# Two-layer transformer with attention, gated recurrence and Fourier token mixing

A Trainium2 kernel in Tile, and a series of changes to it. Each change is traced through the code, then its result is given.

The kernel runs two layers over 256 context tokens and 1024 image tokens, holding activations transposed in eight 128-channel tiles. Each layer normalises into `hh` and `hl`, a high and a low part for three-term matmuls in `mm3`, and then runs attention, a gated recurrence and a Fourier mixer. Their operands and results pass through DRAM buffers such as `dq`, `dg` and `dmix`, and `out_proj` and `ffn` add into `xT`. Wide tiles share the 26 slots of tag `s5`, weight slabs rotate through the tags `raw`, `wh` and `wl`, and each PSUM tag has two buffers. Tile derives the semaphores from the tile accesses and gives slots in the order of first writes.

## The inputs

The reference program's inputs, by name, type and shape:

~~~text
x: float32 [1, 1024, 1024]
c: float32 [1, 1024]
ctx: float32 [1, 256, 1024]
c_ctx: float32 [1024]
w_ada: float32 [2, 1024, 6144]
b_ada: float32 [2, 6144]
w_in: float32 [2, 1024, 2304]
w_four: float32 [2, 256, 256]
q_norm: float32 [2, 64]
k_norm: float32 [2, 64]
hg_lb_logits: float32 [2, 2, 256]
hg_norm: float32 [2, 64]
w_out: float32 [2, 1024, 1024]
w_gate: float32 [2, 1024, 2816]
w_up: float32 [2, 1024, 2816]
w_down: float32 [2, 2816, 1024]
final_norm: float32 [1024]
~~~

## The kernel

This version passes the check below. Parts that the changes do not touch are left out, as marked.

~~~python
from contextlib import ExitStack
import numpy as np
import concourse.bass as bass
import concourse.tile as tile
from concourse import mybir
from concourse._compat import with_exitstack
F32 = mybir.dt.float32
F32R = mybir.dt.float32r
U8 = mybir.dt.uint8
AF = mybir.ActivationFunctionType
ALU = mybir.AluOpType
AX = mybir.AxisListType
PSUM = bass.MemoryType.PSUM
P = 128
D = 1024
KD = 8
S = 1024
CTX = 256
T = S + CTX
DEPTH = 2
DFF = 2816
NFF = DFF // P
EPS = 1e-6
OFF_Q, OFF_K, OFF_V, OFF_FF, OFF_FB, OFF_I, OFF_HQ, OFF_G = 256, 768, 896, 1024, 1280, 1536, 1792, 2048
LEVELS = (64, 32, 16, 8, 4, 2, 1)
def _round12(a):
    b = np.ascontiguousarray(a, np.float32).view(np.uint32).astype(np.uint64)
    b = (b + 0x7FF + ((b >> 12) & 1)) & 0xFFFFF000
    return b.astype(np.uint32).view(np.float32)
def _constants():
    c = {}
    c["ident"] = np.eye(P, dtype=np.float32)
    blk = np.zeros((P, P), np.float32)
    blk[:64, :64] = 1
    blk[64:, 64:] = 1
    c["blk"] = blk
    pm = np.zeros((P, P), np.float32)
    for o in range(P):
        h, a, half, i = o // 64, (o // 32) % 2, (o // 16) % 2, o % 16
        src = h * 64 + a * 32 + (1 - half) * 16 + i
        pm[src, o] = -1.0 if half == 0 else 1.0
    c["perm"] = pm
    n = np.arange(S)
    row = (n // 64).astype(np.float32)
    col = (n % 64).astype(np.float32)
    freqs = (np.float32(10000.0) ** (-np.arange(0, 32, 2, dtype=np.float32) / np.float32(32))).astype(np.float32)
    ang = np.zeros((P, S), np.float32)
    for d in range(P):
        a, i = (d // 32) % 2, d % 16
        ang[d] = (row if a == 0 else col) * freqs[i]
    c["cos"] = np.cos(ang).astype(np.float32)
    c["sin"] = np.sin(ang).astype(np.float32)
    m = np.arange(64)
    th = 2 * np.pi * (np.outer(m, m) % 64) / 64
    for nm, f in (("cd", np.cos), ("sd", np.sin)):
        b = np.zeros((P, P), np.float64)
        b[:64, :64] = f(th)
        b[64:, 64:] = f(th)
        c[nm] = b.astype(np.float32)
    n1 = np.arange(256)
    dft = np.zeros((4, P, 2, 4, 256), np.float32)
    for k2 in range(4):
        th = 2 * np.pi * (np.outer(n1, 4 * np.arange(256) + k2) % 1024) / 1024
        for f, (fn, sg) in enumerate(((np.cos, 1.0), (np.sin, -1.0))):
            full = (sg * fn(th)).astype(np.float32)
            hi = _round12(full)
            lo = _round12(full - hi)
            for part, v in ((0, hi), (1, lo)):
                dft[2 * f + part, :, :, k2, :] = v.reshape(2, P, 256).transpose(1, 0, 2)
    c["dft"] = dft
    s = np.arange(P)[:, None]
    t = np.arange(P)[None, :]
    masks = []
    for mm in LEVELS[1:]:
        masks.append((s // (2 * mm) == t // (2 * mm)) & (s // mm != t // mm))
    masks.append(s == t)
    c["masks"] = np.ascontiguousarray(np.stack(masks, 1)).astype(np.int32)
    return c
NS5 = 26
RAWB = 3
WB = 2
TB = 4
BB = 12
CHUNKS = ((0, 256), (256, 512), (768, 512))
class Kern:
    def __init__(self, ctx, tc, I, C, out, dbg=None, stop=99):
        self.tc, self.nc, self.I, self.C, self.out = tc, tc.nc, I, C, out
        self.dbg = dbg or {}
        self.stop = stop
        E = ctx.enter_context
        self.cst = E(tc.tile_pool(name="cst", bufs=1))
        self.s5 = E(tc.tile_pool(name="s5", bufs=NS5))
        self.wp = E(tc.tile_pool(name="wp", bufs=3))
        self.tp = E(tc.tile_pool(name="tp", bufs=3))
        self.sp = E(tc.tile_pool(name="sp", bufs=4))
        self.pp = E(tc.tile_pool(name="pp", bufs=2, space=PSUM))
        self.dr = E(tc.tile_pool(name="dr", bufs=1, space=bass.MemoryType.DRAM))
        self.n = 0
    def five(self, name, dt=F32, shape=(P, T)):
        return self.s5.tile(list(shape), dt, tag="s5", name=name)
    def t2(self, name, dt=F32, tag="t2", bufs=TB):
        return self.tp.tile([P, 512], dt, tag=tag, name=name, bufs=bufs)
    def ps(self, tag, name, shape=(P, 512), dt=F32):
        return self.pp.tile(list(shape), dt, tag=tag, name=name)
    def split(self, src, hi, lo):
        self.nc.scalar.copy(out=hi, in_=src)
        self.nc.vector.tensor_tensor(out=lo, in0=src, in1=hi, op=ALU.subtract)
    def mm3(self, out, terms):
        n = len(terms)
        for i, (lh, ll, rh, rl) in enumerate(terms):
            self.nc.tensor.matmul(out, lh, rh, start=(i == 0), stop=False)
            self.nc.tensor.matmul(out, lh, rl, start=False, stop=False)
            self.nc.tensor.matmul(out, ll, rh, start=False, stop=(i == n - 1))
    def dump(self, name, ap):
        if name in self.dbg:
            self.nc.sync.dma_start(out=self.dbg[name], in_=ap)
    def exp_ln_set(self, after=None):
        nc = self.nc
        load = mybir.InstLoadActFuncSet(name=nc.get_next_instruction_name(), engine=mybir.EngineType.Activation,
                                        act_func_set_id=6, ins=[], outs=[])
        with self.tc.issue_after(after) if after is not None else ExitStack():
            nc.scalar.add_instruction(load)
        return load
    def consts(self):
        nc, C, I = self.nc, self.C, self.I
        self.c = {}
        for nm in ("ident", "blk"):
            self.c[nm] = self.cst.tile(list(C[nm].shape), F32, name="c_" + nm)
            nc.sync.dma_start(out=self.c[nm], in_=C[nm])
        self.c["masks"] = self.cst.tile([P, 7, P], U8, name="c_masks")
        mi = self.five("mi", mybir.dt.int32, (P, 7, P))
        nc.sync.dma_start(out=mi, in_=C["masks"])
        nc.vector.tensor_copy(out=self.c["masks"], in_=mi)
        ones = self.cst.tile([P, P], F32, name="ones")
        nc.vector.memset(ones, 1.0)
        self.c["ones"] = ones
        eps = self.cst.tile([P, 1], F32, name="eps")
        nc.vector.memset(eps, EPS)
        self.eps = eps
        rows = self.t2("rows")[:, 0:P]
        nc.vector.memset(rows, 0.0)
        nc.sync.dma_start(out=rows[0:8], in_=I["c"].rearrange("o (k p) -> (o k) p", p=P))
        nc.sync.dma_start(out=rows[8:16], in_=I["c_ctx"].rearrange("(k p) -> k p", p=P))
        nc.sync.dma_start(out=rows[16:24], in_=I["hg_lb_logits"].rearrange("a b (j p) -> (a b j) p", p=P))
        nc.sync.dma_start(out=rows[24:120], in_=I["b_ada"].rearrange("l (m p) -> (l m) p", p=P))
        for i, nm in enumerate(("q_norm", "k_norm", "hg_norm")):
            for h in range(2):
                nc.sync.dma_start(out=rows[120 + 2 * i:122 + 2 * i, 64 * h:64 * h + 64], in_=I[nm])
        self.last_silu = nc.scalar.activation(out=rows[0:16], in_=rows[0:16], func=AF.Silu).ins
        ptr = self.ps("mx", "ptr")
        nc.tensor.transpose(ptr[:, 0:P], rows, self.c["ident"])
        colv = self.cst.tile([P, P], F32, name="colv")
        nc.vector.tensor_copy(out=colv, in_=ptr[:, 0:P])
        self.colv = colv
        sc32 = self.cst.tile([P, KD, 32], F32, name="sc32")
        nc.vector.memset(sc32, 0.0)
        nc.vector.tensor_copy(out=sc32[:, :, 0:2], in_=colv[:, 0:16].rearrange("p (v k) -> p k v", v=2))
        self.sc32 = sc32
    def lower_bounds(self):
        nc = self.nc
        lg = self.colv[:, 16:24].rearrange("p (a b j) -> p a b j", a=2, b=2)
        self.lb = self.cst.tile([P, 2, 2], F32, name="lb")
        self.om = self.cst.tile([P, 2, 2], F32, name="om")
        self.lnom = self.cst.tile([P, 2, 2], F32, name="lnom")
        mxv = self.cst.tile([P, 2, 2], F32, name="lbmx")
        e = self.cst.tile([P, 2, 2, 2], F32, name="lbe")
        z = self.cst.tile([P, 2, 2, 2], F32, name="lbz")
        sm = self.cst.tile([P, 2, 2], F32, name="lbs")
        v = nc.vector
        v.tensor_tensor(out=mxv, in0=lg[:, :, 0], in1=lg[:, :, 1], op=ALU.max)
        for b in range(2):
            v.tensor_tensor(out=z[:, :, b], in0=lg[:, :, b], in1=mxv, op=ALU.subtract)
        nc.scalar.activation(out=e, in_=z, func=AF.Exp)
        v.tensor_tensor(out=sm, in0=e[:, :, 0], in1=e[:, :, 1], op=ALU.add)
        v.reciprocal(out=mxv, in_=sm)
        v.tensor_tensor(out=self.lb, in0=e[:, :, 1], in1=mxv, op=ALU.mult)
        v.tensor_tensor(out=self.om, in0=e[:, :, 0], in1=mxv, op=ALU.mult)
        nc.scalar.activation(out=sm, in_=sm, func=AF.Ln)
        v.tensor_tensor(out=self.lnom, in0=z[:, :, 0], in1=sm, op=ALU.subtract)
    def gain(self, nm, l):
        r = {"q_norm": 120, "k_norm": 122, "hg_norm": 124}[nm] + l
        return self.colv[:, r:r + 1]
    def ada(self, l, thirds=(0, 1, 2)):
        nc = self.nc
        if thirds[0] == 0:
            self.mod[l] = self.cst.tile([P, 6, KD, 2], F32, name=f"mod{l}")
        for a in thirds:
            acc = self.ps("pv", f"ada{l}_{a}")
            for k in range(KD):
                for h in range(2):
                    w = self.wp.tile([P, 1024], F32, tag="raw", name=f"wa{l}_{a}_{k}_{h}", bufs=RAWB)
                    c0 = a * 2048 + h * 1024
                    nc.sync.dma_start(out=w, in_=self.I["w_ada"][l, k * P:(k + 1) * P, c0:c0 + 1024])
                    for g in range(2):
                        q = 2 * h + g
                        nc.tensor.matmul(acc[32 * q:32 * q + 32], self.sc32[:, k, :], w[:, g * 512:(g + 1) * 512],
                                         start=(k == 0), stop=(k == KD - 1))
            rowsb = self.t2(f"adar{l}_{a}")
            nc.scalar.copy(out=rowsb, in_=acc)
            pt = self.ps("mx", f"adat{l}_{a}")
            for b in range(4):
                nc.tensor.transpose(pt[:, b * P:(b + 1) * P], rowsb[:, b * P:(b + 1) * P], self.c["ident"])
            src = pt.rearrange("p (b q r) -> p q b r", b=4, q=4)
            dst = self.mod[l].rearrange("p v (hh b) s -> p (v hh) b s", b=4)[:, 4 * a:4 * a + 4]
            bia = self.colv[:, 24 + 48 * l + 16 * a:24 + 48 * l + 16 * a + 16].rearrange("p (q b) -> p q b", b=4)
            for s in range(2):
                nc.vector.tensor_tensor(out=dst[:, :, :, s], in0=src[:, :, :, s], in1=bia, op=ALU.add)
            for vec in (1, 4):
                lo, hi = 2 * a, 2 * a + 2
                if lo <= vec < hi:
                    nc.vector.tensor_scalar(out=self.mod[l][:, vec], in0=self.mod[l][:, vec], scalar1=1.0, scalar2=None, op0=ALU.add)
    def rstd(self, ss, n, width, name):
        r = self.t2(name, tag="rstd", bufs=2)
        self.nc.scalar.activation(out=r[:, :n], in_=ss[:, :n], func=AF.Ln, scale=1.0 / width, bias=self.eps)
        self.nc.scalar.activation(out=r[:, :n], in_=r[:, :n], func=AF.Exp, scale=-0.5)
        return r
    def modulate(self, src, d, s, l, vsc, vsh, hi, lo):
        nc = self.nc
        n = src.shape[-1]
        sc, sh = self.mod[l][:, vsc, d, s:s + 1], self.mod[l][:, vsh, d, s:s + 1]
        h = self.t2("hf")[:, :n]
        nc.vector.tensor_scalar(out=h, in0=src, scalar1=sc, scalar2=sh, op0=ALU.mult, op1=ALU.add)
        nc.scalar.copy(out=hi, in_=h)
        nc.vector.tensor_tensor(out=lo, in0=h, in1=hi, op=ALU.subtract)
    def new_h(self, tag):
        self.hh = [self.five(f"{tag}hh{d}", F32R) for d in range(KD)]
        self.hl = [self.five(f"{tag}hl{d}", F32R) for d in range(KD)]
    def first_norm(self):
        nc, I = self.nc, self.I
        self.new_h("a0")
        for ci, (c0, n) in enumerate(CHUNKS):
            xs = []
            for t in range(n // P):
                tok = c0 + t * P
                xt = self.five(f"xt{tok}", shape=(P, D))
                src = I["ctx"][0, tok:tok + P] if ci == 0 else I["x"][0, tok - CTX:tok - CTX + P]
                nc.sync.dma_start(out=xt, in_=src)
                ss = self.sp.tile([P, 1], F32, name="fss")
                junk = self.five(f"junk{tok}", shape=(P, D))
                nc.scalar.activation(out=junk, in_=xt, func=AF.Square, accum_out=ss)
                nc.scalar.activation(out=ss, in_=ss, func=AF.Ln, scale=1.0 / D, bias=self.eps)
                nc.scalar.activation(out=ss, in_=ss, func=AF.Exp, scale=-0.5)
                nc.vector.tensor_scalar(out=xt, in0=xt, scalar1=ss, scalar2=None, op0=ALU.mult)
                xs.append(xt)
            for d in range(KD):
                pt = self.ps("mm", f"xtp{ci}_{d}")
                for t, xt in enumerate(xs):
                    nc.tensor.transpose(pt[:, t * P:(t + 1) * P], xt[:, d * P:(d + 1) * P], self.c["ident"])
                self.modulate(pt[:, :n], d, 1 if ci == 0 else 0, 0, 1, 0, self.hh[d][:, c0:c0 + n], self.hl[d][:, c0:c0 + n])
    def norm_chunk(self, tag, l, vsc, vsh, ci):
        nc = self.nc
        c0, n = CHUNKS[ci]
        ss = self.ps("mx", f"{tag}ss{ci}")
        for d in range(KD):
            sq = self.t2("sq")
            nc.scalar.activation(out=sq[:, :n], in_=self.xT[d][:, c0:c0 + n], func=AF.Square)
            nc.tensor.matmul(ss[:, :n], self.c["ones"], sq[:, :n], start=(d == 0), stop=(d == KD - 1))
        r = self.rstd(ss, n, D, f"{tag}r{ci}")
        for d in range(KD):
            t = self.t2("nt")
            nc.vector.tensor_tensor(out=t[:, :n], in0=self.xT[d][:, c0:c0 + n], in1=r[:, :n], op=ALU.mult)
            self.modulate(t[:, :n], d, 1 if ci == 0 else 0, l, vsc, vsh, self.hh[d][:, c0:c0 + n], self.hl[d][:, c0:c0 + n])
    def slab(self, src, name, width=P):
        nc = self.nc
        raw = self.wp.tile([P, KD, width], F32, tag="raw", name="r" + name, bufs=RAWB)
        nc.sync.dma_start(out=raw, in_=src)
        hi = self.wp.tile([P, KD, width], F32R, tag="wh", name="h" + name, bufs=WB)
        lo = self.wp.tile([P, KD, width], F32R, tag="wl", name="l" + name, bufs=WB)
        self.split(raw, hi, lo)
        return hi, lo
    def proj(self, l, c0, chunks, consume):
        hi, lo = self.slab(self.I["w_in"][l, :, c0:c0 + P].rearrange("(k p) c -> p k c", p=P), f"win{l}_{c0}")
        for ci in chunks:
            t0, n = CHUNKS[ci]
            acc = self.ps("mm", f"u{l}_{c0}_{ci}")
            self.mm3(acc[:, :n], [(hi[:, k], lo[:, k], self.hh[k][:, t0:t0 + n], self.hl[k][:, t0:t0 + n]) for k in range(KD)])
            consume(ci, t0, n, acc[:, :n])
# ... lines 278 to 299 left out
    def attention_setup(self, l):
        nc = self.nc
        self.cos = self.five(f"cos{l}", shape=(P, S))
        self.sin = self.five(f"sin{l}", shape=(P, S))
        nc.sync.dma_start(out=self.cos, in_=self.C["cos"])
        nc.sync.dma_start(out=self.sin, in_=self.C["sin"])
        self.permg = {}
        for nm in ("q_norm", "k_norm"):
            self.permg[nm] = self.sp.tile([P, P], F32, tag="pg" + nm, name=f"pg{nm}{l}", bufs=1)
            nc.sync.dma_start(out=self.permg[nm], in_=self.C["perm"])
            nc.vector.tensor_scalar(out=self.permg[nm], in0=self.permg[nm], scalar1=self.gain(nm, l), scalar2=None, op0=ALU.mult)
    def keys(self, l):
        nc = self.nc
        self.K1 = [self.five(f"K1_{l}_{g}", F32R) for g in range(2)]
        self.K2 = [self.five(f"K2_{l}_{g}", F32R) for g in range(2)]
        for g in range(2):
            nc.gpsimd.memset(self.K2[g][64:P].bitcast(F32), 1.0)
        def consume(ci, t0, n, acc):
            k = self.t2("kro")[:, :n]
            self.qk_norm_rope(l, "k_norm", ci, t0, n, acc, k)
            for g in range(2):
                own = slice(64 * g, 64 * g + 64)
                oth = slice(64 - 64 * g, P - 64 * g)
                nc.scalar.copy(out=self.K1[g][own, t0:t0 + n], in_=k[own])
                nc.vector.tensor_tensor(out=self.K1[g][oth, t0:t0 + n], in0=k[own], in1=self.K1[g][own, t0:t0 + n], op=ALU.subtract)
                nc.scalar.copy(out=self.K2[g][0:64, t0:t0 + n], in_=k[own])
        self.proj(l, OFF_K, (0, 1, 2), consume)
    def values(self, l):
        nc = self.nc
        W = 384
        src = self.I["w_in"][l].rearrange("(k p) c -> p k c", p=P)
        his = [self.five(f"wvh{l}_{i}", F32R) for i in range(3)]
        los = [self.five(f"wvl{l}_{i}", F32R) for i in range(3)]
        wh = [his[k // 3][:, (k % 3) * W:(k % 3 + 1) * W] for k in range(KD)]
        wl = [los[k // 3][:, (k % 3) * W:(k % 3 + 1) * W] for k in range(KD)]
        for k in range(KD):
            raw = self.wp.tile([P, W], F32, tag="raw", name=f"rv{l}_{k}", bufs=RAWB)
            nc.sync.dma_start(out=raw[:, 0:P], in_=src[:, k, OFF_V:OFF_V + P])
            nc.sync.dma_start(out=raw[:, P:W], in_=src[:, k, OFF_I:OFF_I + 256])
            self.split(raw, wh[k], wl[k])
        self.VH = self.sp.tile([P, 20, 65], F32R, tag="VH", name=f"VH{l}", bufs=1)
        self.VL = self.five(f"VL{l}", F32R, (P, 20, 64))
        nc.gpsimd.memset(self.VH[:, :, 64:65].bitcast(F32), 1.0)
        for t in range(10):
            acc = self.ps("mm", f"v{l}_{t}")
            ts = slice(t * P, (t + 1) * P)
            self.mm3(acc[:, :W], [(self.hh[k][:, ts], self.hl[k][:, ts], wh[k], wl[k]) for k in range(KD)])
            self.split(acc[:, 0:P].rearrange("p (g e) -> p g e", g=2), self.VH[:, 2 * t:2 * t + 2, 0:64], self.VL[:, 2 * t:2 * t + 2])
            vi = self.t2("vi")
            nc.vector.tensor_copy(out=vi[:, 0:256], in_=acc[:, P:W])
            nc.sync.dma_start(out=self.dv[:, t, :], in_=vi[:, 0:256])
    def queries(self, l, j):
        nc = self.nc
        def consume(ci, t0, n, acc):
            q = self.t2("qro")[:, :n]
            self.qk_norm_rope(l, "q_norm", ci, t0, n, acc, q)
            nc.sync.dma_start(out=self.dq[j][:, t0:t0 + n], in_=q)
        self.proj(l, OFF_Q + j * P, (0, 1, 2) if l == 0 else (1, 2), consume)
# ... lines 358 to 373 left out
    def head_max(self, l, h, Q1, Q2):
# ... lines 375 to 378 left out
        mp = self.sp.tile([P, 10, 3], F32, tag="mp", name="mp", bufs=2)
# ... lines 380 to 387 left out
        m = self.sp.tile([P, 10], F32, tag="m", name="m", bufs=2)
# ... lines 389 to 391 left out
        mh = self.sp.tile([10, P], F32R, tag="mh", name="mh", bufs=1)
        ml = self.sp.tile([10, P], F32R, tag="ml", name="ml", bufs=1)
# ... lines 394 to 427 left out
    def simple_out(self, idx):
        def consume(ci, t0, n, acc):
            u = self.t2("uo")
            self.nc.scalar.copy(out=u[:, :n], in_=acc)
            self.nc.sync.dma_start(out=self.du[idx][:, t0:t0 + n], in_=u[:, :n])
        return consume
    def log_sigmoid(self, acc, n):
        nc = self.nc
        a = self.t2("lsa", tag="b2", bufs=BB)[:, :n]
        nc.scalar.activation(out=a, in_=acc, func=AF.Abs)
        nc.scalar.activation(out=a, in_=a, func=AF.Exp, scale=-1.0)
        nc.scalar.activation(out=a, in_=a, func=AF.Ln, bias=self.c["ones"][:, 0:1])
        lf = self.t2("lsf", tag="b2", bufs=BB)[:, :n]
        nc.vector.scalar_tensor_tensor(out=lf, in0=acc, scalar=0.0, in1=a, op0=ALU.min, op1=ALU.subtract)
        return lf
    def gate_out(self, l, dr, j):
        nc = self.nc
        v = nc.vector
        def consume(ci, t0, n, acc):
# ... lines 447 to 452 left out
            else:
                v.scalar_tensor_tensor(out=lk, in0=lf, scalar=self.lnom[:, dr, j:j + 1], in1=acc, op0=ALU.add, op1=ALU.subtract)
                v.tensor_scalar(out=lf, in0=lf, scalar1=-41.0, scalar2=None, op0=ALU.max)
                nc.scalar.activation(out=lf, in_=lf, func=AF.Exp)
                nc.scalar.activation(out=lf, in_=lf, func=AF.Ln, scale=self.om[:, dr, j:j + 1], bias=self.lb[:, dr, j:j + 1])
# ... lines 458 to 471 left out
            for nm, t in (("cs", cs), ("ck", lk), ("kk", kk)):
                nc.sync.dma_start(out=self.dg[nm, dr, j][:, t0:t0 + n], in_=t)
        return consume
    def silu_out(self, j):
        nc = self.nc
        def consume(ci, t0, n, acc):
            lf = self.log_sigmoid(acc, n)
            nc.scalar.activation(out=lf, in_=lf, func=AF.Exp)
            u = self.t2("uo")
            nc.vector.tensor_tensor(out=u[:, :n], in0=acc, in1=lf, op=ALU.mult)
            nc.sync.dma_start(out=self.dsg[j][:, t0:t0 + n], in_=u[:, :n])
        return consume
    def hgrn(self, l, j):
        nc = self.nc
        v = nc.vector
        nctx = 2
        first = 0 if l == 0 else nctx
        c3 = lambda ap: ap.rearrange("p (c t) -> p c t", t=P)
        def load(src, name, t0=0):
            t = self.five(f"{name}{l}_{j}")
            nc.sync.dma_start(out=t[:, t0:], in_=src[:, t0:])
            return t
        cs = [load(self.dg["cs", dr, j], f"cs{dr}") for dr in range(2)]
        ck = [load(self.dg["ck", dr, j], f"ck{dr}") for dr in range(2)]
        vt = self.five(f"vt{l}_{j}", shape=(P, 10, P))
        nc.sync.dma_start(out=vt, in_=self.dv[:, :, j * P:(j + 1) * P])
        et = []
        for dr in range(2):
            e = self.sp.tile([P, 10], F32, tag=f"et{dr}", name=f"et{dr}", bufs=2)
            nc.scalar.activation(out=e, in_=self.tot[dr][j], func=AF.Exp)
            et.append(e)
        KV = [self.five(f"KV{l}_{j}_{dr}", shape=(P, 10, P)) for dr in range(2)]
        ST = [self.five(f"ST{l}_{j}_{dr}", shape=(P, 10, P)) for dr in range(2)]
        for dr in range(2):
            nc.gpsimd.memset(ST[dr], 0.0)
            for c0 in range(0, 10, 2):
# ... lines 508 to 510 left out
                if dr == 0:
                    v.tensor_tensor(out=c3(kd), in0=c3(ck[0][:, sl]), in1=self.tot[0][j][:, c0:c0 + 2, None].to_broadcast([P, 2, P]), op=ALU.add)
                    nc.scalar.activation(out=kd, in_=kd, func=AF.Exp)
                else:
# ... lines 515 to 526 left out
                for hh in range(2):
                    r = slice(64 * hh, 64 * hh + 64)
                    v.scalar_tensor_tensor(out=ST[dr][r, b, r], in0=ST[dr][r, a, r], scalar=et[dr][r, a:a + 1],
                                           in1=KV[dr][r, a, r], op0=ALU.mult, op1=ALU.add)
        q = self.five(f"hq{l}_{j}")
        nc.sync.dma_start(out=q[:, first * P:], in_=self.du[2 + j][:, first * P:])
        kk = [load(self.dg["kk", dr, j], f"kk{dr}", first * P) for dr in range(2)]
        sg = self.five(f"sg{l}_{j}")
        nc.sync.dma_start(out=sg[:, first * P:], in_=self.dsg[j][:, first * P:])
        pieces = [(c, n) for c, n in ((0, 2), (2, 4), (6, 4)) if c >= first]
        for c0, nch in pieces:
            n = nch * P
            sl = slice(c0 * P, c0 * P + n)
            CF, EB, CKF, CKB, qq = cs[0][:, sl], cs[1][:, sl], ck[0][:, sl], ck[1][:, sl], q[:, sl]
            lv = lambda nm: self.t2(nm, tag="b2", bufs=BB)[:, :n]
            qd = []
            e = lv("qdf")
            nc.scalar.activation(out=e, in_=CF, func=AF.Exp)
            v.tensor_tensor(out=e, in0=e, in1=qq, op=ALU.mult)
            qd.append(e)
            e = lv("qdb")
            v.tensor_tensor(out=c3(e), in0=self.tot[1][j][:, c0:c0 + nch, None].to_broadcast([P, nch, P]), in1=c3(EB), op=ALU.subtract)
            nc.scalar.activation(out=e, in_=e, func=AF.Exp)
            v.tensor_tensor(out=e, in0=e, in1=qq, op=ALU.mult)
            qd.append(e)
            at = [lv(f"at{hh}") for hh in range(2)]
            for li, m in enumerate(LEVELS + (0,)):
# ... lines 554 to 575 left out
                for hh in range(2):
                    if li == 0:
                        nc.scalar.copy(out=at[hh], in_=lp[hh])
                    else:
                        v.copy_predicated(out=c3(at[hh]), mask=self.c["masks"][:, None, li - 1].to_broadcast([P, nch, P]), data=c3(lp[hh]))
            o = self.ps("pv", "ho")
            for c in range(nch):
                os = o[:, c * P:(c + 1) * P]
                nc.tensor.matmul(os, ST[0][:, c0 + c], qd[0][:, c * P:(c + 1) * P], start=True, stop=False)
                nc.tensor.matmul(os, ST[1][:, c0 + c], qd[1][:, c * P:(c + 1) * P], start=False, stop=False)
                for hh in range(2):
                    r = slice(64 * hh, 64 * hh + 64)
                    nc.tensor.matmul(o[r, c * P:(c + 1) * P], vt[:, c0 + c, r], at[hh][:, c * P:(c + 1) * P], start=False, stop=True)
            sq = lv("osq")
            nc.scalar.activation(out=sq, in_=o[:, :n], func=AF.Square)
# ... lines 591 to 594 left out
            v.tensor_tensor(out=y, in0=o[:, :n], in1=rs[:, :n], op=ALU.mult)
            v.scalar_tensor_tensor(out=y, in0=y, scalar=self.gain("hg_norm", l), in1=sg[:, sl], op0=ALU.mult, op1=ALU.mult)
            nc.sync.dma_start(out=self.dmix[6 + j, :, sl], in_=y)
    def fourier(self, l):
        nc = self.nc
        v = nc.vector
        two = lambda nm, dt=F32: self.five(nm, dt, (P, 2, 512))
        ABs = [two(f"ab{l}{p}", F32R) for p in range(2)]
        AB = [[ABs[p][:, i] for p in range(2)] for i in range(2)]
        for i in range(2):
# ... lines 605 to 611 left out
            self.split(pa, AB[i][0], AB[i][1])
        t0 = 0 if l == 0 else CTX
        U = []
        for i in range(2):
# ... lines 616 to 626 left out
        def pq(tok):
            acc = self.ps("mm", "pq")
            ts = slice(tok, tok + P)
            self.mm3(acc, [(U[i][0][:, ts], U[i][1][:, ts], AB[i][0], AB[i][1]) for i in range(2)])
            return acc
        def transform(Y, k2, scale, put):
            for ch in range(2):
                acc = self.ps("pv", "fo")
                terms = []
                for f in range(2):
                    cs = slice(f * 256 + ch * P, f * 256 + ch * P + P)
                    for kt in range(2):
                        terms.append((Y[kt][0][:, cs], Y[kt][1][:, cs], dft[2 * f][kt][:, k2], dft[2 * f + 1][kt][:, k2]))
                self.mm3(acc[:, 0:256], terms)
                put(ch, acc[:, 0:256], scale)
        if l == 0:
# ... lines 643 to 645 left out
            Y = [(Yh[:, kt], Yl[:, kt]) for kt in range(2)]
            def put(ch, acc, scale):
                o = self.t2("fco")
                nc.scalar.activation(out=o[:, 0:256], in_=acc, func=AF.Copy, scale=scale)
                nc.sync.dma_start(out=self.dmix[ch, :, 0:CTX], in_=o[:, 0:256])
            transform(Y, 0, 1.0 / 128, put)
        R = [[], [], [], []]
        for kt in range(2):
            za, zb, dd = two("za"), two("zb"), two("zd")
            for b in range(4):
                nc.scalar.copy(out=(za if b < 2 else zb)[:, b % 2], in_=pq(CTX + b * 256 + kt * P))
            v.tensor_tensor(out=dd, in0=za, in1=zb, op=ALU.subtract)
            v.tensor_tensor(out=za, in0=za, in1=zb, op=ALU.add)
# ... lines 659 to 662 left out
            A, B = slice(0, 256), slice(256, 512)
# ... lines 664 to 672 left out
        O = [self.five(f"fo{l}{ch}", shape=(P, 256, 4)) for ch in range(2)]
        def put(k2):
            def f(ch, acc, scale):
                nc.scalar.activation(out=O[ch][:, :, k2], in_=acc, func=AF.Copy, scale=scale)
            return f
        for k2 in range(4):
            transform(R[k2], k2, 1.0 / 256, put(k2))
        for ch in range(2):
            nc.sync.dma_start(out=self.dmix[ch, :, CTX:], in_=O[ch].rearrange("p a b -> p (a b)"))
    def residual(self, l):
        nc = self.nc
        self.xT = [self.five(f"xT{l}_{d}") for d in range(KD)]
        if l == 0:
            for ci, (c0, n) in enumerate(CHUNKS):
                xs = []
                for t in range(n // P):
                    tok = c0 + t * P
                    xt = self.five(f"xu{tok}", shape=(P, D))
                    src = self.I["ctx"][0, tok:tok + P] if ci == 0 else self.I["x"][0, tok - CTX:tok - CTX + P]
                    nc.sync.dma_start(out=xt, in_=src)
                    xs.append(xt)
                for d in range(KD):
                    pt = self.ps("mx", "xup")
                    for t, xt in enumerate(xs):
                        nc.tensor.transpose(pt[:, t * P:(t + 1) * P], xt[:, d * P:(d + 1) * P], self.c["ident"])
                    nc.scalar.copy(out=self.xT[d][:, c0:c0 + n], in_=pt[:, :n])
        else:
            for d in range(KD):
                nc.sync.dma_start(out=self.xT[d][:, CTX:], in_=self.dx[d][:, CTX:])
    def out_proj(self, l):
        nc = self.nc
        chunks = (0, 1, 2) if l == 0 else (1, 2)
        t0 = 0 if l == 0 else CTX
        mh = [self.five(f"mh{l}_{k}", F32R) for k in range(KD)]
        ml = [self.five(f"ml{l}_{k}", F32R) for k in range(KD)]
        for k in (2, 3, 4, 5, 0, 1, 6, 7):
            for ci in chunks:
                c0, n = CHUNKS[ci]
                m = self.t2("mixf")
                nc.sync.dma_start(out=m[:, :n], in_=self.dmix[k, :, c0:c0 + n])
                self.split(m[:, :n], mh[k][:, c0:c0 + n], ml[k][:, c0:c0 + n])
        for d in range(KD):
            hi, lo = self.slab(self.I["w_out"][l, :, d * P:(d + 1) * P].rearrange("(k p) c -> p k c", p=P), f"wo{l}_{d}")
            for ci in chunks:
                c0, n = CHUNKS[ci]
                acc = self.ps("mm", "oacc")
                self.mm3(acc[:, :n], [(hi[:, k], lo[:, k], mh[k][:, c0:c0 + n], ml[k][:, c0:c0 + n]) for k in (2, 3, 4, 5, 0, 1, 6, 7)])
                self.add_residual(l, 2, d, ci, acc)
    def add_residual(self, l, vec, d, ci, acc):
        c0, n = CHUNKS[ci]
        s = 1 if ci == 0 else 0
        x = self.xT[d][:, c0:c0 + n]
        self.nc.vector.scalar_tensor_tensor(out=x, in0=acc[:, :n], scalar=self.mod[l][:, vec, d, s:s + 1], in1=x, op0=ALU.mult, op1=ALU.add)
    def ffn(self, l):
        nc = self.nc
        I = self.I
        chunks = (0, 1, 2) if l == 0 else (1, 2)
        for g in range(NFF // 2):
            A = {}
            for i in range(2):
                f0 = (2 * g + i) * P
                gh, gl = self.slab(I["w_gate"][l, :, f0:f0 + P].rearrange("(k p) c -> p k c", p=P), f"wg{l}_{f0}")
                uh, ul = self.slab(I["w_up"][l, :, f0:f0 + P].rearrange("(k p) c -> p k c", p=P), f"wu{l}_{f0}")
                for ci in chunks:
                    c0, n = CHUNKS[ci]
                    cs = slice(c0, c0 + n)
                    pg, pu = self.ps("mm", "pg"), self.ps("sc", "pu")
                    self.mm3(pg[:, :n], [(gh[:, k], gl[:, k], self.hh[k][:, cs], self.hl[k][:, cs]) for k in range(KD)])
                    self.mm3(pu[:, :n], [(uh[:, k], ul[:, k], self.hh[k][:, cs], self.hl[k][:, cs]) for k in range(KD)])
                    sg = self.t2("sg")
                    self.last_silu = nc.scalar.activation(out=sg[:, :n], in_=pg[:, :n], func=AF.Silu).ins
                    a = self.t2("fa")
                    nc.vector.tensor_tensor(out=a[:, :n], in0=pu[:, :n], in1=sg[:, :n], op=ALU.mult)
                    A[i, ci] = [self.t2(f"a{p}", F32R, tag="b2", bufs=BB)[:, :n] for p in "hl"]
                    self.split(a[:, :n], *A[i, ci])
            dn = []
            for i in range(2):
                f0 = (2 * g + i) * P
                dn.append(self.slab(I["w_down"][l, f0:f0 + P, :].rearrange("p (k c) -> p k c", c=P), f"wd{l}_{f0}"))
            for ci in chunks:
                c0, n = CHUNKS[ci]
                cs = slice(c0, c0 + n)
                for d in range(KD):
                    acc = self.ps("pv" if d % 2 else "mx", "fd")
                    self.mm3(acc[:, :n], [(dn[i][0][:, d], dn[i][1][:, d], *A[i, ci]) for i in range(2)])
                    self.add_residual(l, 5, d, ci, acc)
    def final(self):
        nc = self.nc
        gf = self.five("gf", shape=(P, D))
        nc.sync.dma_start(out=gf, in_=self.I["final_norm"].rearrange("(o d) -> o d", o=1).to_broadcast([P, D]))
        for t in range(S // P):
            xt = self.five(f"xo{t}", shape=(P, D))
            ss = self.sp.tile([P, 2], F32, name="oss2")
            for b in range(2):
                pt = self.ps("mm", "xop")
                for d in range(4):
                    nc.tensor.transpose(pt[:, d * P:(d + 1) * P], self.xT[4 * b + d][:, CTX + t * P:CTX + (t + 1) * P], self.c["ident"])
                nc.scalar.activation(out=xt[:, b * 512:(b + 1) * 512], in_=pt, func=AF.Square, accum_out=ss[:, b:b + 1])
                nc.vector.tensor_copy(out=xt[:, b * 512:(b + 1) * 512], in_=pt)
            r = self.sp.tile([P, 1], F32, name="orr")
            nc.vector.tensor_tensor(out=r, in0=ss[:, 0:1], in1=ss[:, 1:2], op=ALU.add)
            nc.scalar.activation(out=r, in_=r, func=AF.Ln, scale=1.0 / D, bias=self.eps)
            nc.scalar.activation(out=r, in_=r, func=AF.Exp, scale=-0.5)
            nc.vector.scalar_tensor_tensor(out=xt, in0=xt, scalar=r, in1=gf, op0=ALU.mult, op1=ALU.mult)
            nc.sync.dma_start(out=self.out[0, t * P:(t + 1) * P, :], in_=xt)
    def run(self):
        nc = self.nc
        self.mod = {}
        self.dq = [self.dr.tile([P, T], F32, name=f"dq{i}") for i in range(4)]
        self.dv = self.dr.tile([P, 10, 256], F32, name="dv")
        self.du = [self.dr.tile([P, T], F32, name=f"du{i}") for i in range(4)]
        self.dsg = [self.dr.tile([P, T], F32, name=f"dsg{i}") for i in range(2)]
        self.dg = {(nm, dr, j): self.dr.tile([P, T], F32, name=f"d{nm}{dr}{j}") for nm in ("cs", "ck", "kk") for dr in range(2) for j in range(2)}
        self.dmix = self.dr.tile([KD, P, T], F32, name="dmix")
        self.dx = [self.dr.tile([P, T], F32, name=f"dx{i}") for i in range(KD)]
        self.tot = [[self.cst.tile([P, 10], F32, name=f"tot{dr}{j}") for j in range(2)] for dr in range(2)]
        self.consts()
        for l in range(DEPTH):
            if self.layer(l):
                return
        with self.tc.issue_after(self.exp_ln_set(self.last_silu)):
            self.final()
    def layer(self, l):
        nc = self.nc
        if True:
            load = self.exp_ln_set(self.last_silu)
            with self.tc.issue_after(load):
                if self.mixers(l):
                    return True
            self.ffn(l)
            for d in range(KD):
                if ("x2_%d" % l) in self.dbg:
                    nc.sync.dma_start(out=self.dbg["x2_%d" % l][d][:, CTX * l:], in_=self.xT[d][:, CTX * l:])
            if self.stop <= 2 + 2 * l:
                return True
    def mixers(self, l):
        nc = self.nc
        if l == 0:
            self.lower_bounds()
            self.ada(0, (0,))
        if True:
            if l == 0:
                self.first_norm()
            else:
                self.new_h("a1")
                for ci in range(3):
                    self.norm_chunk("a1", 1, 1, 0, ci)
                for d in range(KD):
                    nc.sync.dma_start(out=self.dx[d][:, CTX:], in_=self.xT[d][:, CTX:])
            full = (0, 1, 2)
            part = (0, 1, 2) if l == 0 else (1, 2)
            self.values(l)
            self.attention_setup(l)
            self.keys(l)
            for j in range(4):
                self.queries(l, j)
            for j in range(4):
                Q1, Q2 = self.head_operands(l, j)
                for a in range(2):
                    self.head_max(l, 2 * j + a, Q1[a], Q2[a])
                    self.head_attend(l, 2 * j + a, Q1[a], Q2[a])
            for i in range(2):
                self.proj(l, i * P, part, self.simple_out(i))
            for j in range(2):
                for dr in range(2):
                    self.proj(l, (OFF_FF, OFF_FB)[dr] + j * P, full, self.gate_out(l, dr, j))
                self.proj(l, OFF_HQ + j * P, part, self.simple_out(2 + j))
                self.proj(l, OFF_G + j * P, part, self.silu_out(j))
            if l == 0:
                self.ada(0, (1, 2))
                self.ada(1)
            for j in range(2):
                self.hgrn(l, j)
            self.fourier(l)
            self.residual(l)
            self.out_proj(l)
            for d in range(KD):
                if ("x1_%d" % l) in self.dbg:
                    nc.sync.dma_start(out=self.dbg["x1_%d" % l][d][:, CTX * l:], in_=self.xT[d][:, CTX * l:])
            if "mix%d" % l in self.dbg:
                nc.sync.dma_start(out=self.dbg["mix%d" % l], in_=self.dmix)
            if self.stop <= 1 + 2 * l:
                return True
            self.new_h(f"f{l}")
            for ci in (0, 1, 2) if l == 0 else (1, 2):
                self.norm_chunk(f"f{l}", l, 4, 3, ci)
@with_exitstack
def build(ctx: ExitStack, tc: tile.TileContext, I, C, out, dbg=None, stop=99):
    Kern(ctx, tc, I, C, out, dbg, stop).run()
_INS = ["x", "c", "ctx", "c_ctx", "w_ada", "b_ada", "w_in", "w_four", "q_norm", "k_norm",
        "hg_lb_logits", "hg_norm", "w_out", "w_gate", "w_up", "w_down", "final_norm"]
def kernel(**inputs):
    import concourse.bacc as bacc
    from concourse.bass_utils import run_bass_kernel_spmd
    nc = bacc.Bacc("TRN2", target_bir_lowering=False, num_devices=1)
    arrays, I, C = {}, {}, {}
    for name in _INS:
        a = np.ascontiguousarray(inputs[name])
        arrays[f"in_{name}_dram"] = a
        I[name] = nc.dram_tensor(f"in_{name}_dram", a.shape, mybir.dt.from_np(a.dtype), kind="ExternalInput").ap()
    for name, a in _constants().items():
        arrays[f"const_{name}_dram"] = a
        C[name] = nc.dram_tensor(f"const_{name}_dram", a.shape, mybir.dt.from_np(a.dtype), kind="ExternalInput").ap()
    out = nc.dram_tensor("out_0_dram", (1, S, D), F32, kind="ExternalOutput").ap()
    with tile.TileContext(nc) as tc:
        build(tc, I, C, out)
    r = run_bass_kernel_spmd(nc, [arrays], core_ids=[0])
    return r.results[0]["out_0_dram"]
~~~

## The check

Each version is built for the chip and then run in the instruction-level simulator with its race detector on. The run must end, and the outputs must be finite and agree with the reference within bounds. A version can fail by a data race (a PSUM bank conflict among them), a semaphore race, a deadlock, NaN or inf, wrong values, a read of memory that it has not written, or a refusal by the build. The simulator fills memory that was never written with NaN and refuses most reads of bytes that still belong to an earlier tile. Tile gives a tile its slot at its first write; tiles of one tag take their slots in the order in which the code first writes them, while other ready work may be reordered; a deadlock over slots is found when the kernel is built.

## Change 1, to the kernel above

~~~diff
--- before.py
+++ after.py
@@ -848,14 +848,18 @@
             self.out_proj(l)
             for d in range(KD):
                 if ("x1_%d" % l) in self.dbg:
-                    nc.sync.dma_start(out=self.dbg["x1_%d" % l][d][:, CTX * l:], in_=self.xT[d][:, CTX * l:])
+                    nc.sync.dma_start(out=self.dbg["x1_%d" % l][d], in_=self.xT[d])
             if "mix%d" % l in self.dbg:
                 nc.sync.dma_start(out=self.dbg["mix%d" % l], in_=self.dmix)
             if self.stop <= 1 + 2 * l:
-                return True
-            self.new_h(f"f{l}")
-            for ci in (0, 1, 2) if l == 0 else (1, 2):
-                self.norm_chunk(f"f{l}", l, 4, 3, ci)
+                return
+            self.ffn(l)
+            for d in range(KD):
+                if ("x2_%d" % l) in self.dbg:
+                    nc.sync.dma_start(out=self.dbg["x2_%d" % l][d], in_=self.xT[d])
+            if self.stop <= 2 + 2 * l:
+                return
+        self.final()
 @with_exitstack
 def build(ctx: ExitStack, tc: tile.TileContext, I, C, out, dbg=None, stop=99):
     Kern(ctx, tc, I, C, out, dbg, stop).run()
~~~

The change removes `new_h` and the `norm_chunk` loop from the end of `mixers`, puts calls to `ffn` and `final` there, returns no value at the stop points and dumps whole `xT` tiles. Two things are to be checked: whether `self.hh` and `self.hl` hold the normalised `xT` when `ffn` reads them, and whether `ffn` runs once per layer and `final` once after the last.

In layer 0 `first_norm` calls `self.new_h("a0")`, and the `new_h` behind `out_proj` is gone. `ffn` reads `self.hh[k][:, cs]` and `self.hl[k][:, cs]`, so it multiplies those 16 old tiles and no norm of `xT`. `mixers` returns None after its own `ffn` and `final`, so `layer` calls `ffn` again: two `ffn` calls per layer, and `final` in each layer and once more in `run`. Both are faults of value; the build meets the slots first.

The 16 old tiles keep 16 of `NS5 = 26` slots until `ffn` reads them. Ten are left for `fourier`, which stops first. For its context `transform` it needs the eight tables `dft[i][kt]` of 4 × 256 columns, while the two `ABs` tiles and the four `U` parts of 1280 columns are kept for the later `pq` calls: 14 wide tiles against ten. Behind it `residual` and `out_proj` need 8 `xT`, 8 `mh` and 8 `ml` at once: 40 against 26.

The first two `w_out` slabs fill tag `wh` (`WB = 2`) and leave only after matmuls over all eight `mh[k]`. The `w_gate` slabs queue behind them, so `ffn` cannot read the old tiles, and their slots never return: a deadlock.

Verdict: it deadlocks.

Result: the version deadlocked.

~~~text
DeadlockException: Deadlock detected!
Tile hwo0_2_8446 (needed by I-8448, InstTensorCopy from kernel.py::106) is waiting for a slot of tag 'wh' of pool 'wp' (bufs=2); all of that tag's slots are held by hwo0_0_8278, hwo0_1_8362.
Tile rwo0_5_8696 (needed by I-8697, InstDMACopy from kernel.py::266) is waiting for a slot of tag 'raw' of pool 'wp' (bufs=3); all of that tag's slots are held by rwo0_2_8444, rwo0_3_8528, rwo0_4_8612.
Tile pq_7791 (needed by I-7792, InstMatmult from kernel.py::111) is waiting for a slot of tag 'mm' of pool 'pp' (bufs=2); all of that tag's slots are held by pq_7738, pq_7747.
[cut]
~~~

## Change 2, to the kernel above

~~~diff
--- before.py
+++ after.py
@@ -74,7 +74,7 @@
     for mm in LEVELS[1:]:
         masks.append((s // (2 * mm) == t // (2 * mm)) & (s // mm != t // mm))
     masks.append(s == t)
-    c["masks"] = np.ascontiguousarray(np.stack(masks, 1)).astype(np.int32)
+    c["masks"] = np.ascontiguousarray(np.stack(masks, 1)).astype(np.uint8)
     return c
 NS5 = 26
 RAWB = 3
@@ -114,13 +114,6 @@
     def dump(self, name, ap):
         if name in self.dbg:
             self.nc.sync.dma_start(out=self.dbg[name], in_=ap)
-    def exp_ln_set(self, after=None):
-        nc = self.nc
-        load = mybir.InstLoadActFuncSet(name=nc.get_next_instruction_name(), engine=mybir.EngineType.Activation,
-                                        act_func_set_id=6, ins=[], outs=[])
-        with self.tc.issue_after(after) if after is not None else ExitStack():
-            nc.scalar.add_instruction(load)
-        return load
     def consts(self):
         nc, C, I = self.nc, self.C, self.I
         self.c = {}
@@ -128,9 +121,7 @@
             self.c[nm] = self.cst.tile(list(C[nm].shape), F32, name="c_" + nm)
             nc.sync.dma_start(out=self.c[nm], in_=C[nm])
         self.c["masks"] = self.cst.tile([P, 7, P], U8, name="c_masks")
-        mi = self.five("mi", mybir.dt.int32, (P, 7, P))
-        nc.sync.dma_start(out=mi, in_=C["masks"])
-        nc.vector.tensor_copy(out=self.c["masks"], in_=mi)
+        nc.sync.dma_start(out=self.c["masks"], in_=C["masks"])
         ones = self.cst.tile([P, P], F32, name="ones")
         nc.vector.memset(ones, 1.0)
         self.c["ones"] = ones
@@ -156,9 +147,7 @@
         nc.vector.memset(sc32, 0.0)
         nc.vector.tensor_copy(out=sc32[:, :, 0:2], in_=colv[:, 0:16].rearrange("p (v k) -> p k v", v=2))
         self.sc32 = sc32
-    def lower_bounds(self):
-        nc = self.nc
-        lg = self.colv[:, 16:24].rearrange("p (a b j) -> p a b j", a=2, b=2)
+        lg = colv[:, 16:24].rearrange("p (a b j) -> p a b j", a=2, b=2)
         self.lb = self.cst.tile([P, 2, 2], F32, name="lb")
         self.om = self.cst.tile([P, 2, 2], F32, name="om")
         self.lnom = self.cst.tile([P, 2, 2], F32, name="lnom")
@@ -727,6 +716,9 @@
         nc = self.nc
         I = self.I
         chunks = (0, 1, 2) if l == 0 else (1, 2)
+        self.new_h(f"f{l}")
+        for ci in chunks:
+            self.norm_chunk(f"f{l}", l, 4, 3, ci)
         for g in range(NFF // 2):
             A = {}
             for i in range(2):
@@ -740,7 +732,7 @@
                     self.mm3(pg[:, :n], [(gh[:, k], gl[:, k], self.hh[k][:, cs], self.hl[k][:, cs]) for k in range(KD)])
                     self.mm3(pu[:, :n], [(uh[:, k], ul[:, k], self.hh[k][:, cs], self.hl[k][:, cs]) for k in range(KD)])
                     sg = self.t2("sg")
-                    self.last_silu = nc.scalar.activation(out=sg[:, :n], in_=pg[:, :n], func=AF.Silu).ins
+                    nc.scalar.activation(out=sg[:, :n], in_=pg[:, :n], func=AF.Silu)
                     a = self.t2("fa")
                     nc.vector.tensor_tensor(out=a[:, :n], in0=pu[:, :n], in1=sg[:, :n], op=ALU.mult)
                     A[i, ci] = [self.t2(f"a{p}", F32R, tag="b2", bufs=BB)[:, :n] for p in "hl"]
@@ -787,30 +779,8 @@
         self.dx = [self.dr.tile([P, T], F32, name=f"dx{i}") for i in range(KD)]
         self.tot = [[self.cst.tile([P, 10], F32, name=f"tot{dr}{j}") for j in range(2)] for dr in range(2)]
         self.consts()
+        self.ada(0, (0,))
         for l in range(DEPTH):
-            if self.layer(l):
-                return
-        with self.tc.issue_after(self.exp_ln_set(self.last_silu)):
-            self.final()
-    def layer(self, l):
-        nc = self.nc
-        if True:
-            load = self.exp_ln_set(self.last_silu)
-            with self.tc.issue_after(load):
-                if self.mixers(l):
-                    return True
-            self.ffn(l)
-            for d in range(KD):
-                if ("x2_%d" % l) in self.dbg:
-                    nc.sync.dma_start(out=self.dbg["x2_%d" % l][d][:, CTX * l:], in_=self.xT[d][:, CTX * l:])
-            if self.stop <= 2 + 2 * l:
-                return True
-    def mixers(self, l):
-        nc = self.nc
-        if l == 0:
-            self.lower_bounds()
-            self.ada(0, (0,))
-        if True:
             if l == 0:
                 self.first_norm()
             else:
@@ -848,14 +818,18 @@
             self.out_proj(l)
             for d in range(KD):
                 if ("x1_%d" % l) in self.dbg:
-                    nc.sync.dma_start(out=self.dbg["x1_%d" % l][d][:, CTX * l:], in_=self.xT[d][:, CTX * l:])
+                    nc.sync.dma_start(out=self.dbg["x1_%d" % l][d], in_=self.xT[d])
             if "mix%d" % l in self.dbg:
                 nc.sync.dma_start(out=self.dbg["mix%d" % l], in_=self.dmix)
             if self.stop <= 1 + 2 * l:
-                return True
-            self.new_h(f"f{l}")
-            for ci in (0, 1, 2) if l == 0 else (1, 2):
-                self.norm_chunk(f"f{l}", l, 4, 3, ci)
+                return
+            self.ffn(l)
+            for d in range(KD):
+                if ("x2_%d" % l) in self.dbg:
+                    nc.sync.dma_start(out=self.dbg["x2_%d" % l][d], in_=self.xT[d])
+            if self.stop <= 2 + 2 * l:
+                return
+        self.final()
 @with_exitstack
 def build(ctx: ExitStack, tc: tile.TileContext, I, C, out, dbg=None, stop=99):
     Kern(ctx, tc, I, C, out, dbg, stop).run()
~~~

The change deletes `exp_ln_set`, loads uint8 masks directly, merges `lower_bounds` into `consts` and `layer` and `mixers` into `run`, and moves the second norm into `ffn`. Two things are to be checked: whether every ScalarE activation has its function's table active without the explicit loads, and whether the `hh` and `hl` tiles that `ffn` creates get `s5` slots and are filled before its matmuls read them.

The printed activations use Silu, Exp, Ln, Square, Abs and Copy, and the deleted method put a load of set 6 into the ScalarE stream. The Trainium skill's page "ScalarE: Activation LUTs" states that a pass of the compiler back end puts a load before every activation that needs one. The Silu in `consts` and `ffn` and the Ln and Exp in `rstd` therefore find their tables; the explicit load chose a set and was no condition.

When the matmuls of `out_proj` have run, `mh` and `ml` give back 16 slots and eight `xT` tiles stay. `new_h` in `ffn` asks for 16, so 8 + 16 = 24 of `NS5 = 26` are held. `norm_chunk` runs over the same `chunks` tuple as the matmuls and writes all eight `hh` and `hl` pieces of each chunk; Tile orders these writes before the `mm3` reads. `self.ffn(l)` stands in the loop and `self.final()` behind it, giving two calls and one. The masks are uint8 on both sides of their DMA.

Verdict: it passes the check.

Result: the version passed the check.

## Change 3, on top of change 2

~~~diff
--- before.py
+++ after.py
@@ -137,7 +137,7 @@
         for i, nm in enumerate(("q_norm", "k_norm", "hg_norm")):
             for h in range(2):
                 nc.sync.dma_start(out=rows[120 + 2 * i:122 + 2 * i, 64 * h:64 * h + 64], in_=I[nm])
-        self.last_silu = nc.scalar.activation(out=rows[0:16], in_=rows[0:16], func=AF.Silu).ins
+        nc.scalar.activation(out=rows[0:16], in_=rows[0:16], func=AF.Silu)
         ptr = self.ps("mx", "ptr")
         nc.tensor.transpose(ptr[:, 0:P], rows, self.c["ident"])
         colv = self.cst.tile([P, P], F32, name="colv")
@@ -791,9 +791,9 @@
                     nc.sync.dma_start(out=self.dx[d][:, CTX:], in_=self.xT[d][:, CTX:])
             full = (0, 1, 2)
             part = (0, 1, 2) if l == 0 else (1, 2)
-            self.values(l)
             self.attention_setup(l)
             self.keys(l)
+            self.values(l)
             for j in range(4):
                 self.queries(l, j)
             for j in range(4):
~~~

The change drops the `self.last_silu` assignment in `consts` and calls `values` after `attention_setup` and `keys` instead of before them. Two things are to be checked: whether `VH`, `VL` and `dv` are written before attention and `hgrn` read them, and whether the `NS5` slots of tag `s5` cover all tiles live when `values` first writes `wvh`, `wvl` and `VL`.

`values` writes `VH`, `VL` and `dv` in the ten trips of `for t in range(10)`, and it still stands before `queries`, the attention loop and `hgrn`. Tile tracks the accesses and orders the later reads behind these writes, so this place holds.

When `values` starts, tag `s5` holds 16 `hh` and `hl` tiles, `cos`, `sin`, two `K1` and two `K2`: 22 of `NS5 = 26`. For k = 0 to 5 `split` writes `his[0]`, `los[0]`, `his[1]` and `los[1]`, which fills the tag. `wh[6]` lies in `his[2]`, the 27th tile; `los[2]` and `VL` would make 29.

Each accumulation of `values` runs over all eight k, so no `wvh` or `wvl` tile is released before `wh[6]` exists. Its ten `mm` tiles stand ahead of those that `proj` takes for `queries`, and the tag has two buffers. `queries` thus cannot read `hh` and `hl`, use `cos` and `sin`, or feed the attention that `K1` and `K2` are kept for. No slot returns: a deadlock.

Verdict: it deadlocks.

Result: the version deadlocked.

~~~text
DeadlockException: Deadlock detected!
Tile VH1_15985 (needed by I-15987, InstMemset from kernel.py::331) is waiting for a slot of tag 'VH' of pool 'sp' (bufs=1); all of that tag's slots are held by VH0_738.
Tile pgq_norm1_15781 (needed by I-15782, InstDMACopy from kernel.py::298) is waiting for a slot of tag 'pgq_norm' of pool 'sp' (bufs=1); all of that tag's slots are held by pgq_norm0_534.
Tile wvh0_2_694 (needed by I-731, InstTensorCopy from kernel.py::106) is waiting for a slot of tag 's5' of pool 's5' (bufs=26); all of that tag's slots are held by K1_0_0_540, K1_0_1_541, K2_0_0_542, K2_0_1_543, a0hh0_234, a0hh1_235, a0hh2_236, a0hh3_237, a0hh4_238, a0hh5_239, a0hh6_240, a0hh7_241, a0hl0_242, a0hl1_243, a0hl2_244, a0hl3_245, a0hl4_246, a0hl5_247, a0hl6_248, a0hl7_249, cos0_530, sin0_531, wvh0_0_692, wvh0_1_693, wvl0_0_695, wvl0_1_696.
[cut]
~~~
